# Retention RMS sum: the ones-matmul over squared outputs moved from fp32 to a high/low float32r pair

A Trainium2 kernel in raw Bass, reviewed for correctness before it was run.

## The reference

~~~python
import jax, jax.numpy as jnp
from jax import lax
import numpy as np
D_MODEL = 1024
BATCH = 1
SEQ = 512
DEPTH = 2
DIL_GROUPS = ((128, 1), (512, 4), (2048, 16))
N_GROUPS = 3
A_HEADS = 8
A_HEAD_DIM = 64
A_WIDTH = N_GROUPS * A_HEADS * A_HEAD_DIM
A_OUT = A_HEADS * A_HEAD_DIM
ROT_DIM = A_HEAD_DIM // 4
ROPE_THETA = 500000.0
ATT_BLOCK = 128
NEG_INF = -1e30
R_HEADS = 4
R_KEY_DIM = 128
R_VAL_DIM = 256
R_QK = R_HEADS * R_KEY_DIM
R_V = R_HEADS * R_VAL_DIM
R_CHUNK = 128
R_ROT_BASE = 10000.0
D_FF = 4 * D_MODEL
NORM_EPS = 1e-6
_SIZES = (A_WIDTH, A_WIDTH, A_WIDTH, R_QK, R_QK, R_V, R_V, D_MODEL, D_MODEL)
D_IN = sum(_SIZES)
SPLIT_POINTS = tuple(sum(_SIZES[:i + 1]) for i in range(len(_SIZES) - 1))
kernel_name = "dilated_attn_retention_gated_hybrid"
def rmsnorm(x, g):
    xf = x.astype(jnp.float32)
    y = xf * lax.rsqrt(jnp.mean(xf * xf, axis=-1, keepdims=True) + NORM_EPS)
    return (y * g.astype(jnp.float32)).astype(x.dtype)
def rotary(x, pos, rot_dim, base):
    half = rot_dim // 2
    inv = 1.0 / (base ** (jnp.arange(half, dtype=jnp.float32) / half))
    ang = pos.astype(jnp.float32)[:, None] * inv[None, :]
    cos = jnp.cos(ang)[None, :, None, :]
    sin = jnp.sin(ang)[None, :, None, :]
    xr = x[..., :rot_dim].astype(jnp.float32)
    x1, x2 = xr[..., :half], xr[..., half:]
    rot = jnp.concatenate([x1 * cos - x2 * sin, x1 * sin + x2 * cos], axis=-1).astype(x.dtype)
    return jnp.concatenate([rot, x[..., rot_dim:]], axis=-1)
def dilated_group_attention(q, k, v, window, dilation):
    b, s, h, dh = q.shape
    span = dilation * ATT_BLOCK
    L = -(-s // span) * span
    n_sub = L // dilation
    nb = n_sub // ATT_BLOCK
    reach = window // dilation
    def to_blocks(t):
        t = jnp.pad(t, ((0, 0), (0, L - s), (0, 0), (0, 0)))
        t = t.reshape(b, n_sub, dilation, h, dh).transpose(0, 2, 3, 1, 4)
        return t.reshape(b, dilation, h, nb, ATT_BLOCK, dh)
    def with_prev(t):
        prev = jnp.pad(t, ((0, 0), (0, 0), (0, 0), (1, 0), (0, 0), (0, 0)))[:, :, :, :-1]
        return jnp.concatenate([prev, t], axis=-2)
    qb, kb, vb = to_blocks(q), to_blocks(k), to_blocks(v)
    kk, vv = with_prev(kb), with_prev(vb)
    scores = jnp.einsum('brhnqd,brhnkd->brhnqk', qb, kk).astype(jnp.float32) * (dh ** -0.5)
    qi = jnp.arange(ATT_BLOCK)[:, None]
    kj = jnp.arange(2 * ATT_BLOCK)[None, :]
    dist = qi + ATT_BLOCK - kj
    band = (dist >= 0) & (dist <= reach)
    blk = jnp.arange(nb)[:, None, None]
    mask = band[None] & ((blk > 0) | (kj >= ATT_BLOCK)[None])
    scores = jnp.where(mask, scores, NEG_INF)
    m = jnp.max(scores, axis=-1, keepdims=True)
    p = jnp.exp(scores - m)
    den = jnp.sum(p, axis=-1, keepdims=True)
    out = jnp.einsum('brhnqk,brhnkd->brhnqd', (p / den).astype(v.dtype), vv)
    lse = (m + jnp.log(den))[..., 0]
    def from_blocks(t):
        rest = t.shape[5:]
        t = t.reshape((b, dilation, h, n_sub) + rest)
        t = jnp.moveaxis(t, 3, 1)
        return t.reshape((b, L, h) + rest)[:, :s]
    return from_blocks(out), from_blocks(lse)
def retention(q, k, v):
    b, s, h, dk = q.shape
    dv = v.shape[-1]
    nc = s // R_CHUNK
    C = R_CHUNK
    lg = jnp.log1p(-(2.0 ** (-5.0 - jnp.arange(h, dtype=jnp.float32))))
    def chunks(t, d):
        return t.astype(jnp.float32).reshape(b, nc, C, h, d).transpose(0, 3, 1, 2, 4)
    qc = chunks(q, dk)
    kc = chunks(k, dk) * (dk ** -0.5)
    vc = chunks(v, dv)
    idx = jnp.arange(C, dtype=jnp.float32)
    diff = idx[:, None] - idx[None, :]
    decay = jnp.where(diff >= 0, jnp.exp(diff[None] * lg[:, None, None]), 0.0)
    zeta = jnp.exp((C - 1 - idx)[None, :] * lg[:, None])
    xi = jnp.exp((idx + 1)[None, :] * lg[:, None])
    chunk_decay = jnp.exp(C * lg)[None, :, None, None]
    inner_s = jnp.einsum('bhncd,bhnmd->bhncm', qc, kc) * decay[None, :, None]
    inner = jnp.einsum('bhncm,bhnme->bhnce', inner_s, vc)
    kv = jnp.einsum('bhncd,bhnce->bhnde', kc * zeta[None, :, None, :, None], vc)
    def step(state, kv_i):
        return state * chunk_decay + kv_i, state
    _, prev_states = lax.scan(step, jnp.zeros((b, h, dk, dv), jnp.float32), jnp.moveaxis(kv, 2, 0))
    prev_states = jnp.moveaxis(prev_states, 0, 2)
    cross = jnp.einsum('bhncd,bhnde->bhnce', qc * xi[None, :, None, :, None], prev_states)
    out = inner + cross
    return out.transpose(0, 2, 3, 1, 4).reshape(b, s, h, dv)
def hybrid_layer(x, g_mix, w_in, w_a, w_b, w_o, g_ffn, w_up, w_down):
    b, s, _ = x.shape
    pos = jnp.arange(s)
    hn = rmsnorm(x, g_mix)
    proj = hn @ w_in
    qa, ka, va, qr, kr, vr, gr, ga, gb = jnp.split(proj, SPLIT_POINTS, axis=-1)
    def heads_a(t):
        return t.reshape(b, s, N_GROUPS * A_HEADS, A_HEAD_DIM)
    qa = rotary(heads_a(qa), pos, ROT_DIM, ROPE_THETA).reshape(b, s, N_GROUPS, A_HEADS, A_HEAD_DIM)
    ka = rotary(heads_a(ka), pos, ROT_DIM, ROPE_THETA).reshape(b, s, N_GROUPS, A_HEADS, A_HEAD_DIM)
    va = va.reshape(b, s, N_GROUPS, A_HEADS, A_HEAD_DIM)
    outs, lses = [], []
    for gi, (window, dilation) in enumerate(DIL_GROUPS):
        o, l = dilated_group_attention(qa[:, :, gi], ka[:, :, gi], va[:, :, gi], window, dilation)
        outs.append(o.astype(jnp.float32))
        lses.append(l)
    wts = jax.nn.softmax(jnp.stack(lses, axis=0), axis=0)
    y_a = jnp.sum(wts[..., None] * jnp.stack(outs, axis=0), axis=0).astype(x.dtype)
    y_a = y_a.reshape(b, s, A_OUT) @ w_a
    qr = rotary(qr.reshape(b, s, R_HEADS, R_KEY_DIM), pos, R_KEY_DIM, R_ROT_BASE)
    kr = rotary(kr.reshape(b, s, R_HEADS, R_KEY_DIM), pos, R_KEY_DIM, R_ROT_BASE)
    ret = retention(qr, kr, vr.reshape(b, s, R_HEADS, R_VAL_DIM))
    ret = ret * lax.rsqrt(jnp.mean(ret * ret, axis=-1, keepdims=True) + NORM_EPS)
    y_b = (jax.nn.silu(gr.astype(jnp.float32)) * ret.reshape(b, s, R_V)).astype(x.dtype) @ w_b
    merged = jax.nn.sigmoid(ga) * y_a + jax.nn.sigmoid(gb) * y_b
    x = x + merged @ w_o
    h2 = rmsnorm(x, g_ffn)
    x = x + jnp.square(jax.nn.relu(h2 @ w_up)) @ w_down
    return x
def setup_inputs(seed: int = 0) -> dict:
    key = jax.random.key(seed)
    ks = jax.random.split(key, 10)
    f32 = jnp.float32
    def w(k, shape, fan_in):
        return jax.random.normal(k, shape, f32) * (fan_in ** -0.5)
    def gain(k, shape):
        return 1.0 + 0.05 * jax.random.normal(k, shape, f32)
    return {
        "x": jax.random.normal(ks[0], (BATCH, SEQ, D_MODEL), f32),
        "mix_norm": gain(ks[1], (DEPTH, D_MODEL)),
        "w_in": w(ks[2], (DEPTH, D_MODEL, D_IN), D_MODEL),
        "w_a": w(ks[3], (DEPTH, A_OUT, D_MODEL), A_OUT),
        "w_b": w(ks[4], (DEPTH, R_V, D_MODEL), R_V),
        "w_o": w(ks[5], (DEPTH, D_MODEL, D_MODEL), D_MODEL),
        "ffn_norm": gain(ks[6], (DEPTH, D_MODEL)),
        "w_up": w(ks[7], (DEPTH, D_MODEL, D_FF), D_MODEL),
        "w_down": w(ks[8], (DEPTH, D_FF, D_MODEL), D_FF),
        "final_norm": gain(ks[9], (D_MODEL,)),
    }
def reference(x, mix_norm, w_in, w_a, w_b, w_o, ffn_norm, w_up, w_down, final_norm):
    for layer in range(DEPTH):
        x = hybrid_layer(x, mix_norm[layer], w_in[layer], w_a[layer], w_b[layer], w_o[layer],
                         ffn_norm[layer], w_up[layer], w_down[layer])
    return rmsnorm(x, final_norm)
_drawn_inputs = setup_inputs
def setup_inputs(seed=0):
    import zlib
    import numpy as np
    out = dict(_drawn_inputs(seed))
    spreads = {}
    factors = {}
    for name, (base, spread) in spreads.items():
        noise = np.random.default_rng([zlib.crc32(name.encode()), seed]).standard_normal(out[name].shape)
        drawn = base * np.exp(spread * noise) if base else spread * noise
        out[name] = __import__('jax').numpy.asarray(drawn.astype(out[name].dtype))
    for name, factor in factors.items():
        out[name] = (out[name] * factor).astype(out[name].dtype)
    return out
~~~

## The kernel before

This version passed the check below.

Parts that the change does not touch are left out, as marked.

~~~python
from contextlib import ExitStack
import concourse.bass as bass
from concourse import mybir
P = 128
F32 = mybir.dt.float32
F32R = mybir.dt.float32r
BF16 = mybir.dt.bfloat16
ALU = mybir.AluOpType
ACT = mybir.ActivationFunctionType
EPS = 1e-6
HALVES = (slice(0, 1024), slice(1024, 2048))
SHUFFLE = [(i + 8 if i < 8 else i - 8) if i < 16 else i for i in range(32)]
UNIT_CREDIT = 4
MM_CREDIT = 4
BANK_CREDIT = 1
def trunk(nc, a):
    S = a["x"].shape[1]
    D = a["x"].shape[2]
    DEPTH = a["w_in"].shape[0]
    KT = D // P
    TB = S // P
    FF = a["w_up"].shape[2]
    GROUPS, PAIRS = 3, 4
    DH = 64
    A_W = GROUPS * PAIRS * P
    HEADS = 2 * PAIRS
    RH, RV = 4, 256
    AW = PAIRS * P
    KA = AW // P
    CH = FF // D
    COL_QR = 3 * A_W
    COL_VR = COL_QR + 2 * RH * P
    COL_GR = COL_VR + RH * RV
    COL_GA = COL_GR + RH * RV
    COL_GB = COL_GA + D
    V_U, P_U, G_U, O_U, M_U = 2, 6, 4, 2, 8
    V0 = 0
    P0 = V0 + GROUPS * V_U
    G0 = P0 + PAIRS * P_U
    O0 = G0 + 4 * G_U
    M0 = O0 + 2 * O_U
    LU = M0 + CH * M_U
    LQ = LU - P0
    with ExitStack() as ctx:
        def sb(name, shape, dt):
            return ctx.enter_context(nc.sbuf_tensor(name, shape, dt))
        def ps(name, cols):
            return ctx.enter_context(nc.psum_tensor(name, [P, cols], F32))
        def sem(name):
            return ctx.enter_context(nc.semaphore(name))
        ident = sb("ident", [P, P], F32)
        ones = sb("ones", [P, P], F32)
        inv_d = sb("inv_d", [P, 1], F32)
        gains = sb("gains", [P, 2 * DEPTH + 1, KT], F32)
        gain = sb("gain", [P, 2, KT], F32)
        std = sb("std", [P, TB], F32)
        rstd = sb("rstd", [P, 2 * TB], F32)
        eps = sb("eps", [P, 1], F32)
        stats = sb("stats", [P, 2 * TB, 2, 2], F32)
        other = sb("other", [P, TB, 2, 2], F32)
        shares = sb("shares", [P, P], F32)
        share = shares[:, 0:16].rearrange("p (w h b) -> p b w h", w=2, h=2)
        least = sb("least", [P, TB, 2], F32)
        tick = sb("tick", [P, 1], F32)
        warm = sb("warm", [P, 1], F32)
        fill = -(-(-nc.sbuf_base // 32) * 32) % 128
        if fill:
            sb("fill", [P, fill // 4], F32)
        x = sb("x", [P, KT, S], F32)
        h_hi = sb("h_hi", [P, KT, S], F32R)
        h_lo = sb("h_lo", [P, KT, S], F32R)
# ... lines 72 to 76 left out
        rstd_all = sb("rstd_all", [P, S], F32)
        decay = sb("decay", [P, S], F32)
        mask = sb("mask", [P, S], F32)
        zone0 = -(-nc.sbuf_base // 128) * 128
        top = {}
        def at(scope, name, shape, dt):
            off = top.get(scope, zone0)
            n = 2 if dt == BF16 else 4
            for d in shape[1:]:
                n *= d
            top[scope] = off + -(-n // 32) * 32
            return nc.alloc_sbuf_tensor_at(name, shape, dt, offset=off)
        z = at("P", "z", [P, KT, S], F32)
        y = at("P", "y", [P, KA, S], F32)
        U = at("P", "U", [P, 2, S], F32)
        spread_share = at("P", "spread_share", [P, 2, S], F32)
        vA = at("P", "vA", [P, TB, A_W], F32)
        qk = at("P", "qk", [P, 2 * GROUPS, S], F32)
        qkR = at("P", "qkR", [P, 2, S], F32)
        vR = at("P", "vR", [P, TB, RV], F32)
        ST = at("P", "ST", [P, sum(range(1, TB + 1)) * P], F32)
        prob = at("P", "prob", [P, 2, S], F32)
        probT = at("P", "probT", [P, 2, 2, S], F32)
        rot = at("P", "rot", [P, S], F32)
        swp = at("P", "swp", [P, S], F32)
        rcos = at("P", "rcos", [P, S], F32)
        silu = at("P", "silu", [P, 2, S], F32)
        rows = decay[0:2 * 2 * TB, 0:P]
        m_hi = at("G", "m_hi", [P, KT, S], F32R)
        m_lo = at("G", "m_lo", [P, KT, S], F32R)
        z_hi = at("G", "z_hi", [P, KT, S], F32R)
        z_lo = at("G", "z_lo", [P, KT, S], F32R)
        pad = top["G"]
        y_hi = at("G", "y_hi", [P, KA, S], F32R)
        y_lo = at("G", "y_lo", [P, KA, S], F32R)
        sB = at("G", "sB", [P, 2, S], F32)
        top["G"] += 9216
        sA = at("G", "sA", [P, 2, S], F32)
        u_hi, u_lo = z_hi, z_lo
        top["N"] = pad
        ssum = at("N", "ssum", [P, S], F32)
        sq = at("N", "sq", [P, 2, S], F32)
        diag = at("N", "diag", [P, TB, P], F32)
        hn = at("N", "hn", [P, 2, S], F32)
        relu = at("N", "relu", [P, 2, S], F32)
        relu2 = at("N", "relu2", [P, 2, S], F32)
        gdiag = at("N", "gdiag", [P, KT, P], F32)
        x_nat = at("X", "x_nat", [P, TB, D], F32)
        stage = at("Y", "stage", [P, TB, D], F32)
        for k_, v_ in top.items():
            assert v_ <= nc.sbuf_usable_end, (k_, v_, nc.sbuf_usable_end)
        pj = [ps(f"pj{i}", S) for i in range(2)]
        sc = ps("sc", 2 * S)
        pt = ps("pt", 2 * S)
        yo = ps("yo", S)
        rb = ps("rb", S)
        sigR = [qkR[:, 0, :], prob[:, 0, :]]
        sqR = [qkR[:, 1, :], prob[:, 1, :]]
        root = prob[:, 1, :]
        xbank = [sc[:, 0:S], sc[:, S:2 * S], pt[:, 0:S], pt[:, S:2 * S], yo[:], rb[:], pj[0][:], pj[1][:]]
        fbank = [xbank[0:2], xbank[2:4], xbank[6:8], xbank[0:2]]
        vbank = xbank[0:4]
# ... lines 139 to 185 left out
        share_exp = sem("share_exp")
        share_step = sem("share_step")
        share_done = sem("share_done")
        rows_turned = sem("rows_turned")
        rows_out = sem("rows_out")
        rows_sent = sem("rows_sent")
        share_in = sem("share_in")
        u_scaled = sem("u_scaled")
        y_done = sem("y_done")
        y_hi_done = sem("y_hi_done")
        y_ready = sem("y_ready")
        decay_in = sem("decay_in")
        st_mm = sem("st_mm")
        st_out = sem("st_out")
        ret_mm = sem("ret_mm")
        ret_sq = sem("ret_sq")
        ret_out = sem("ret_out")
        ret_sum = sem("ret_sum")
        ret_mean = sem("ret_mean")
        ret_std = sem("ret_std")
        ret_rstd = sem("ret_rstd")
        ret_scaled = sem("ret_scaled")
        z_done = sem("z_done")
        g_sigmoid = sem("g_sigmoid")
        silu_done = sem("silu_done")
        gate_sigmoid = sem("gate_sigmoid")
        relu_scaled = sem("relu_scaled")
        split_hi = sem("split_hi")
        split_done = sem("split_done")
        merged = sem("merged")
        m_hi_done = sem("m_hi_done")
        m_ready = sem("m_ready")
        relu2_done = sem("relu2_done")
        u_hi_done = sem("u_hi_done")
        u_ready = sem("u_ready")
        gdiag_done = sem("gdiag_done")
        f_turned = sem("f_turned")
# ... lines 223 to 225 left out
        ST_ORDER = (0, 1, 3, 2)
        ST_BANK = (0, 0, 0, S - P)
# ... lines 228 to 241 left out
        rstd_scratch = nc.dram_tensor("rstd_scratch", [S, 1], F32, kind="Internal").ap()
        scratch = nc.dram_tensor("stats_scratch", [S, 2 * 2], F32, kind="Internal").ap()
        row_scratch = nc.dram_tensor("row_scratch", [2 * 2, S], F32, kind="Internal").ap()
        @block.sync
        def _(sp):
# ... lines 247 to 268 left out
            with sp.Fori(0, DEPTH) as l:
# ... lines 270 to 275 left out
                def residues_of_rstd():
                    sp.wait_ge(rstd_done, l + 1)
                    sp.dma_start(rstd_scratch.rearrange("(b p) c -> p b c", p=P), rstd[:, 0:TB].unsqueeze(2),
                                 allow_slow_non_contiguous=True).then_inc(rstd_sent, 16)
                    sp.wait_ge(rstd_sent, l * 16 + 16)
                    sp.dma_start(rstd[:, TB:2 * TB], rstd_scratch.rearrange("(p r) c -> p (r c)", r=TB)).then_inc(rstd_res, 16)
# ... lines 282 to 315 left out
                with sp.Fori(0, PAIRS - 1) as i:
                    J = l * PAIRS + i
# ... lines 318 to 326 left out
                def gates(p, exchanges=None):
# ... lines 328 to 335 left out
                    half_unit(n + 3, w_a_u[l], p)
                gates(0, True)
                with sp.Fori(1, 4) as p:
                    gates(p)
# ... lines 340 to 359 left out
        def _(act):
            act.wait_ge(const_set, 4)
            nc.scalar.dma_start(gains[:], a["gains"]).then_inc(gains_in, 16)
            nc.scalar.copy(warm[:], eps[:])
            def hi_halves(n, s):
                for i, c in enumerate(HALVES):
                    act.wait_ge(landed[i], n * 16 + 16)
                    nc.scalar.copy(w_hi[s][:, c], raw[:, c]).then_inc(hi_done, 1)
            def ahead(l, base, per, i, u):
                n = l * LU + base + i * per + u + 1
# ... lines 370 to 373 left out
            def square_and_split(J, k):
# ... lines 375 to 377 left out
                act.wait_ge(hn_done, J * KT + k + 1)
                nc.scalar.copy(h_hi[:, k, :], hn[:, k % 2, :]).then_inc(h_hi_done, 1)
            def rms(i):
                act.wait_ge(mean_done, i + 1)
                nc.scalar.activation(std[:], rb[:, 0:TB], ACT.Sqrt, bias=eps[:]).then_inc(std_done, 1)
            def x_copy(k):
                act.wait_ge(x_turned, k + 1)
                nc.scalar.copy(x[:, k, :], xbank[k]).then_inc(x_init, 1)
            def x_split(k):
                act.wait_ge(x_init, k + 1)
# ... lines 388 to 400 left out
            with act.Fori(0, DEPTH) as l:
# ... lines 402 to 407 left out
                def rot_in(i, u, o):
# ... lines 409 to 411 left out
                    if u < GROUPS:
                        nc.scalar.copy(rot[:], pj[o][:]).then_inc(bank_free[o], 1)
                    else:
                        nc.scalar.copy(rot[:], pj[o][:])
                        nc.scalar.copy(swp[0:64, :], pj[o][64:128, :])
                        nc.scalar.copy(swp[64:128, :], pj[o][0:64, :]).then_inc(bank_free[o], 1)
                def exp(J, j):
                    for hh in range(2):
# ... lines 420 to 425 left out
                def probT_out(J, j):
# ... lines 427 to 429 left out
                    c = slice(keys(0, j).start, S)
                    nc.scalar.copy(probT[:, j % 2, :, c], pt[:].rearrange("p (h s) -> p h s", h=2)[:, :, c]).then_inc(att_probT, 1)
                def share_power(J):
                    act.wait_ge(share_diff, J * 3 + 3)
                    nc.scalar.activation(shares[:, 0:16], shares[:, 0:16], ACT.Exp).then_inc(share_exp, 1)
                def rows_copy(J):
                    act.wait_ge(rows_turned, J + 1)
                    nc.scalar.copy(rows, yo[0:2 * 2 * TB, 0:P]).then_inc(rows_out, 1)
                def vR_out(i, o):
                    act.wait_ge(mm_done, (l * LU + P0 + i * P_U + 4) * 2 + o + 1 + MM_CREDIT)
                    if o == 0:
                        act.wait_ge(ret_mm, (l * PAIRS + i) * 2 + 1 + 1)
                    for half in range(2):
                        b = 2 * o + half
                        mm = nc.scalar.activation(vR[:, b, :], pj[o][:, half * RV:(half + 1) * RV], ACT.Copy,
                                                  scale=rstd[:, b:b + 1])
                    mm.then_inc(bank_free[o], 1)
                def ret_square(J, e):
                    act.wait_ge(ret_out, J * 2 + e + 1)
                    nc.scalar.activation(sqR[e], rb[:], ACT.Square).then_inc(ret_sq, 1)
                def gate_sig(i, o):
                    act.wait_ge(bank_free[o], banks(l, P0, P_U, i, 6) + BANK_CREDIT)
                    nc.scalar.activation(sigR[o], silu[:, o, :], ACT.Sigmoid).then_inc(g_sigmoid, 1)
                def ret_root(J):
                    act.wait_ge(ret_mean, J + 1)
                    nc.scalar.activation(root, rb[:], ACT.Sqrt, bias=eps[:], scale=1.0 / RV).then_inc(ret_std, 1)
                def attend(i):
                    J = l * PAIRS + i
                    ahead(l, P0, P_U, i, 3)
                    rot_in(i, 3, 0)
                    rot_in(i, 3, 1)
                    exp(J, 0)
                    ahead(l, P0, P_U, i, 4)
                    probT_out(J, 0)
                    exp(J, 1)
                    vR_out(i, 0)
                    probT_out(J, 1)
                    exp(J, 2)
                    vR_out(i, 1)
                    ahead(l, P0, P_U, i, 5)
                    probT_out(J, 2)
                    exp(J, 3)
                    gate_sig(i, 0)
                    probT_out(J, 3)
                for u in range(GROUPS):
                    ahead(l, P0, P_U, 0, u)
                    rot_in(0, u, 0)
                    rot_in(0, u, 1)
                with act.Fori(0, PAIRS - 1) as i:
                    J = l * PAIRS + i
                    attend(i)
                    ahead(l, P0, P_U, i + 1, 0)
                    ret_square(J, 0)
                    gate_sig(i, 1)
                    share_power(J)
                    ret_square(J, 1)
                    rot_in(i + 1, 0, 0)
                    ret_root(J)
                    rows_copy(J)
                    rot_in(i + 1, 0, 1)
                    ahead(l, P0, P_U, i + 1, 1)
                    rot_in(i + 1, 1, 0)
                    rot_in(i + 1, 1, 1)
                    ahead(l, P0, P_U, i + 1, 2)
                    rot_in(i + 1, 2, 0)
                    rot_in(i + 1, 2, 1)
                attend(PAIRS - 1)
                ahead(l, G0, G_U, 0, 0)
                last = l * PAIRS + PAIRS - 1
                ret_square(last, 0)
                gate_sig(PAIRS - 1, 1)
                share_power(last)
                ret_square(last, 1)
                def split_z(ks):
                    for k in ks:
                        nc.scalar.copy(z_hi[:, k, :], z[:, k, :]).then_inc(split_hi, 1)
                def gate(p, u, o):
                    act.wait_ge(bank_free[o], l * LQ + G0 - P0 + p * G_U + u + 1 + BANK_CREDIT)
                    dst = (sA, sB)[u]
                    nc.scalar.activation(dst[:, o, :], dst[:, o, :], ACT.Sigmoid).then_inc(gate_sigmoid, 1)
                def y_split(j):
                    act.wait_ge(y_done, l * PAIRS + j + 1 + 1)
                    nc.scalar.copy(y_hi[:, j, :], y[:, j, :]).then_inc(y_hi_done, 1)
                gate(0, 0, 0)
                act.wait_ge(z_done, l * KT + KT - 2)
                split_z(range(0, 6))
                ret_root(last)
                rows_copy(last)
                gate(0, 0, 1)
                ahead(l, G0, G_U, 0, 1)
                act.wait_ge(z_done, l * KT + KT)
                split_z(range(6, 8))
# ... lines 522 to 544 left out
                def u_split(c, u, o):
                    t = 2 * u + o if u < 8 else 8 + o
                    act.wait_ge(relu2_done, (l * CH + c) * 8 + t + 1)
                    nc.scalar.copy(u_hi[:, t % 8, :], relu2[:, o, :]).then_inc(u_hi_done, 1)
                def up(c, u):
                    ahead(l, M0, M_U, c, u)
# ... lines 551 to 578 left out
        def _(pool):
            nc.gpsimd.memset(ones[:], 1.0).then_inc(const_set, 1)
            nc.gpsimd.memset(inv_d[:], 1.0 / D).then_inc(const_set, 1)
            nc.gpsimd.memset(eps[:], EPS).then_inc(const_set, 1)
            nc.gpsimd.memset(shares[:], 0.0).then_inc(const_set, 1)
            with pool.Fori(0, DEPTH) as l:
                with pool.Fori(0, PAIRS) as i:
                    J = l * PAIRS + i
# ... lines 587 to 595 left out
        def _(dve):
# ... lines 597 to 606 left out
            def lo(n, s):
                for i, c in enumerate(HALVES):
                    dve.wait_ge(hi_done, n * 2 + i + 1)
                    nc.vector.tensor_tensor(w_lo[s][:, c], raw[:, c], w_hi[s][:, c],
                                            ALU.subtract).then_inc(lo_done, 1)
            def scale_and_split(J, k, g):
                if k >= 2:
# ... lines 614 to 623 left out
                nc.vector.tensor_tensor(h_lo[:, k, :], hn[:, k % 2, :], h_hi[:, k, :],
                                        ALU.subtract).then_inc(h_ready, 1)
            def rms(i):
                dve.wait_ge(std_done, i + 1)
# ... lines 628 to 633 left out
            def rms_spread(l):
                dve.wait_ge(spread_done, l + 1)
                nc.vector.tensor_copy(rstd_all[:], rb[:]).then_inc(rstd_all_done, 1)
                dve.wait_ge(rstd_all_done, 2 * l + 1)
            def rms_squared(l):
                dve.wait_ge(total_done, l + 1)
                nc.vector.tensor_scalar(rstd_all[:], rb[:], 1.0 / D, EPS, ALU.mult, ALU.add).then_inc(mean_sq, 1)
                dve.wait_ge(mean_sq, l + 1)
                nc.vector.reciprocal(rstd_all[:], rstd_all[:]).then_inc(rstd_all_done, 1)
# ... lines 643 to 652 left out
            with dve.Fori(0, DEPTH) as l:
# ... lines 654 to 678 left out
                def rotary(i, u, o):
                    t = 2 * u + o
                    J = l * PAIRS + i
# ... lines 682 to 721 left out
                def shares_begin(J):
# ... lines 723 to 725 left out
                    dve.wait_ge(share_diff, J * 3 + 1)
                    nc.vector.tensor_tensor(share[:, :, 0, :], least[:], own[:, :, 0, :], ALU.subtract).then_inc(share_diff, 1)
                    nc.vector.tensor_tensor(share[:, :, 1, :], least[:], res[:, :, 0, :], ALU.subtract).then_inc(share_diff, 1)
                def shares_end(J):
                    own, res = stats[:, 0:TB], other[:]
# ... lines 731 to 744 left out
                def y_sum(i):
                    J = l * PAIRS + i
# ... lines 747 to 753 left out
                def st_decayed(J, j):
                    dve.wait_ge(st_mm, J * TB + (1, 3, 4, 3)[j])
                    w = S - j * P
                    if j == 0:
                        dve.wait_ge(decay_in, J * 16 + 16)
                    nc.vector.tensor_tensor(ST[:, st0[j]:st0[j] + w], rb[:, ST_BANK[j]:ST_BANK[j] + w], decay[:, 0:w],
                                            ALU.mult).then_inc(st_out, 1)
                def z_of(i, e):
                    return z[:, bass.ds(2 * i + e, 1), :].rearrange("p k s -> p (k s)")
                def ret_copy(i, e):
                    dve.wait_ge(ret_mm, (l * PAIRS + i) * 2 + e + 1 + 2)
                    nc.vector.tensor_scalar(z_of(i, e), rb[:], 1.0, None, ALU.mult).then_inc(ret_out, 1)
                def gate_scale(i, o):
                    dve.wait_ge(mm_done, (l * LU + P0 + i * P_U + 5) * 2 + o + 1 + MM_CREDIT)
                    nc.vector.tensor_tensor(silu[:, o, :], pj[o][:], rstd_all[:], ALU.mult).then_inc(bank_free[o], 1)
                def silu_gate(J, o):
                    dve.wait_ge(g_sigmoid, J * 2 + o + 1)
                    nc.vector.tensor_tensor(silu[:, o, :], silu[:, o, :], sigR[o], ALU.mult).then_inc(silu_done, 1)
                def ret_add(J):
                    dve.wait_ge(ret_sq, J * 2 + 2)
                    nc.vector.tensor_tensor(sqR[0], sqR[1], sqR[0], ALU.add).then_inc(ret_sum, 1)
                def ret_inverse(J):
                    dve.wait_ge(ret_std, J + 1 + 1)
                    nc.vector.reciprocal(root, root).then_inc(ret_rstd, 1)
                def ret_scale(i, e):
                    J = l * PAIRS + i
                    if e == 0:
                        dve.wait_ge(ret_rstd, J + 1)
                    dve.wait_ge(silu_done, J * 2 + e + 1)
                    nc.vector.tensor_tensor(silu[:, e, :], silu[:, e, :], root, ALU.mult).then_inc(ret_scaled, 1)
                    dve.wait_ge(ret_scaled, J * 2 + e + 1)
                    nc.vector.tensor_tensor(z_of(i, e), z_of(i, e), silu[:, e, :], ALU.mult).then_inc(z_done, 1)
                def attend(i):
                    J = l * PAIRS + i
                    n = l * LU + P0 + i * P_U
                    lo(n + 4, 0)
                    rotary(i, 3, 0)
                    masked(J, 0)
                    rotary(i, 3, 1)
                    lo(n + 5, 1)
                    masked(J, 1)
                    st_decayed(J, 0)
                    masked(J, 2)
                    st_decayed(J, 1)
                    st_decayed(J, 3)
                    lo(n + 6, 0)
                    masked(J, 3)
                    st_decayed(J, 2)
                    u_copy(J, 0)
                    gate_scale(i, 0)
                    ret_copy(i, 0)
                    gate_scale(i, 1)
                    silu_gate(J, 0)
                    lo(n + 7, 1)
                    silu_gate(J, 1)
                    shares_begin(J)
                    ret_copy(i, 1)
                    u_copy(J, 1)
                    ret_add(J)
                    shares_end(J)
                for u in range(GROUPS):
                    lo(l * LU + P0 + u + 1, (u + 1) % 2)
                    rotary(0, u, 0)
                    rotary(0, u, 1)
                with dve.Fori(0, PAIRS - 1) as i:
                    J = l * PAIRS + i
                    n = l * LU + P0 + i * P_U
                    attend(i)
                    rotary(i + 1, 0, 0)
                    rotary(i + 1, 0, 1)
                    ret_inverse(J)
                    lo(n + 8, 0)
                    ret_scale(i, 0)
                    rotary(i + 1, 1, 0)
                    ret_scale(i, 1)
                    rotary(i + 1, 1, 1)
                    lo(n + 9, 1)
                    y_sum(i)
                    rotary(i + 1, 2, 0)
                    rotary(i + 1, 2, 1)
                attend(PAIRS - 1)
                def split_z(ks):
                    for k in ks:
                        dve.wait_ge(split_hi, l * KT + k + 1)
                        nc.vector.tensor_tensor(z_lo[:, k, :], z[:, k, :], z_hi[:, k, :],
                                                ALU.subtract).then_inc(split_done, 1)
                def y_split(j):
                    dve.wait_ge(y_hi_done, l * PAIRS + j + 1)
                    nc.vector.tensor_tensor(y_lo[:, j, :], y[:, j, :], y_hi[:, j, :],
                                            ALU.subtract).then_inc(y_ready, 1)
                def gate(p, u, o):
                    dve.wait_ge(mm_done, (l * LU + G0 + p * G_U + u) * 2 + o + 1 + MM_CREDIT)
# ... lines 846 to 848 left out
                def merge(p):
                    J = l * 4 + p
# ... lines 851 to 863 left out
                    for o in range(2):
# ... lines 865 to 871 left out
                        dve.wait_ge(m_hi_done, J * 2 + o + 1)
                        nc.vector.tensor_tensor(ml, sA[:, o, :], mh, ALU.subtract).then_inc(m_ready, 1)
                g0 = l * LU + G0
                last = l * PAIRS + PAIRS - 1
                gate(0, 0, 0)
                split_z(range(0, 6))
                gate(0, 0, 1)
                ret_inverse(last)
                lo(g0 + 2, 0)
                gate(0, 1, 0)
# ... lines 882 to 907 left out
                def relu_square(c, u, o):
# ... lines 909 to 915 left out
                    nc.vector.tensor_tensor(u_lo[:, t % 8, :], relu2[:, o, :], u_hi[:, t % 8, :],
                                            ALU.subtract).then_inc(u_ready, 1)
                lo(l * LU + M0 + 1, 1)
                for k in range(KT):
# ... lines 920 to 949 left out
        def _(pe):
# ... lines 951 to 954 left out
            for k in range(KT):
                if k % (KT // 2) == 0:
                    pe.wait_ge(x_in[k // (KT // 2)], 16)
                for b in range(TB):
                    last = nc.tensor.transpose(xbank[k][:, b * P:(b + 1) * P], x_nat[:, b, k * P:(k + 1) * P],
                                               ident[:])
                last.then_inc(x_turned, 1)
            pe.wait_ge(x_init, TB)
            def mean(J):
# ... lines 964 to 967 left out
            def total(l):
                pe.wait_ge(sum_done, (2 * l + 2) * (KT - 1))
                nc.tensor.matmul(rb[:], ones[:], ssum[:], start=True, stop=True).then_inc(total_done, 1)
            def spread(l):
                pe.wait_ge(diag_done, l + 1)
# ... lines 973 to 975 left out
            def weights(n, half=1):
                pe.wait_ge(lo_done, n * 2 + half + 1 + UNIT_CREDIT)
            def three(out, s, wc, acts, first, last):
                nc.tensor.matmul(out, w_hi[s][:, wc], acts[0], start=first, stop=False)
                nc.tensor.matmul(out, w_hi[s][:, wc], acts[1], start=False, stop=False)
                return nc.tensor.matmul(out, w_lo[s][:, wc], acts[0], start=False, stop=last)
            def tile_half(s, o, acts, ks, kt=KT, ready=None, by_tile=False):
                for k in ks:
                    if ready:
# ... lines 985 to 1004 left out
            for l in range(DEPTH):
                def values_half(g, u):
                    for kk in range(4):
# ... lines 1008 to 1013 left out
                        for b in range(TB):
# ... lines 1015 to 1018 left out
                            else:
                                hh, hl = by_residue(h_hi[:, k, :])[:, b], by_residue(h_lo[:, k, :])[:, b]
                            nc.tensor.matmul(vbank[b], hh, w_hi[u][:, w], start=(k == 0), stop=False)
                            nc.tensor.matmul(vbank[b], hh, w_lo[u][:, w], start=False, stop=False)
                            mm = nc.tensor.matmul(vbank[b], hl, w_hi[u][:, w], start=False, stop=(k == KT - 1))
                            if k == KT - 1 and b < TB - 1:
                                mm.then_inc(v_done, 1)
# ... lines 1026 to 1035 left out
                def queries_keys(i, behind=(None, None)):
                    for u in range(GROUPS):
                        for o in range(2):
                            pe.wait_ge(bank_free[o], l * LQ + i * P_U + u + BANK_CREDIT)
                            weights(l * LU + P0 + i * P_U + u, o)
                            tile_half(u % 2, o, h, range(KT), by_tile=True)
                            if u == 0 and behind[o]:
                                behind[o]()
                def scores(J, j):
# ... lines 1045 to 1051 left out
                    for g, to, k in ((0, c, own), (1, slice(2 * P, 3 * P), Q), (2, slice(3 * P, 4 * P), Q)):
                        for hh in range(2):
                            part = slice(hh * DH, hh * DH + DH)
                            mm = nc.tensor.matmul(sc[:, hh * S + to.start:hh * S + to.stop], qk[part, 2 * g, Q],
                                                  qk[part, 2 * g + 1, k], start=True, stop=True)
                    mm.then_inc(att_qk, 1)
                def turn(J, j):
# ... lines 1059 to 1061 left out
                    for hh in range(2):
                        for b in range(keys(0, j).start // P, 4):
                            mm = nc.tensor.transpose(pt[:, hh * S + b * P:hh * S + (b + 1) * P],
                                                     prob[:, hh, b * P:(b + 1) * P], ident[:])
                    mm.then_inc(att_turned, 1)
                def values(i, jj):
                    J = l * PAIRS + i
# ... lines 1069 to 1072 left out
                    for j in (2 * jj, 2 * jj + 1):
                        for side in range(2):
                            at_ = (j % 2) * 2 * P + side * P
                            terms = [(0, 0, j - 1), (1, 0, j)][0 if j else 1:] if side == 0 else [(2, 1, j), (3, 2, j)]
                            for t, (blk, g, vb) in enumerate(terms):
                                for hh in range(2):
                                    part = slice(hh * DH, hh * DH + DH)
                                    w = g * AW + i * P + hh * DH
                                    mm = nc.tensor.matmul(yo[part, at_:at_ + P], vA[:, vb, w:w + DH],
                                                          probT[:, j % 2, hh, blk * P:(blk + 1) * P],
                                                          start=(t == 0), stop=(t == len(terms) - 1))
                    mm.then_inc(att_pv, 1)
                def st(i, j):
                    J = l * PAIRS + i
# ... lines 1087 to 1092 left out
                    at_, w = ST_BANK[j], S - j * P
                    nc.tensor.matmul(rb[:, at_:at_ + w], qkR[:, 1, j * P:(j + 1) * P], qkR[:, 0, j * P:S],
                                     start=True, stop=True).then_inc(st_mm, 1)
                def ret(i, e):
                    J = l * PAIRS + i
                    if e == 0:
                        pe.wait_ge(st_out, J * TB + TB + 1)
                        for o in range(2):
                            pe.wait_ge(bank_free[o], l * LQ + i * P_U + 5 + BANK_CREDIT)
                    else:
                        pe.wait_ge(ret_out, J * 2 + 1)
                        pe.wait_ge(ret_sq, J * 2 + 1)
                    for j in range(TB):
                        w = S - j * P
                        mm = nc.tensor.matmul(rb[:, j * P:S], vR[:, j, e * P:(e + 1) * P],
                                              ST[:, st0[j]:st0[j] + w], start=(j == 0), stop=(j == TB - 1))
                    mm.then_inc(ret_mm, 1)
                def ret_ones(J):
                    pe.wait_ge(ret_sum, J + 1)
                    pe.wait_ge(ret_out, J * 2 + 2)
                    nc.tensor.matmul(rb[:], ones[:], sqR[0], start=True, stop=True).then_inc(ret_mean, 1)
                def share_rows(J):
                    pe.wait_ge(share_done, J + 1)
                    nc.tensor.matmul(yo[:, 0:P], shares[:], ident[:], start=True, stop=True).then_inc(rows_turned, 1)
                def attend(i):
                    J = l * PAIRS + i
                    n = l * LU + P0 + i * P_U
                    q = l * LQ + i * P_U
                    for s in range(12):
                        u, o, half = 3 + s // 4, s // 2 % 2, s % 2
                        sl = u % 2
                        if s % 4 == 0:
                            weights(n + u, 1 if u == 4 else 0)
                        if s % 4 == (2 if u == 3 else 1) and u != 4:
                            weights(n + u, 1)
                        if half == 0:
                            pe.wait_ge(bank_free[o], q + u + BANK_CREDIT)
                        if u != 4:
                            tile_half(sl, o, h, range(4 * half, 4 * half + 4), by_tile=(u == 3))
                        else:
                            b = 2 * o + half
                            out = pj[o][:, half * RV:(half + 1) * RV]
                            for k in range(KT):
                                w = slice(k * 256, k * 256 + 256)
                                hh, hl = h_hi[:, k, b * P:(b + 1) * P], h_lo[:, k, b * P:(b + 1) * P]
                                nc.tensor.matmul(out, hh, w_hi[sl][:, w], start=(k == 0), stop=False)
                                nc.tensor.matmul(out, hh, w_lo[sl][:, w], start=False, stop=False)
                                mm = nc.tensor.matmul(out, hl, w_hi[sl][:, w], start=False, stop=(k == KT - 1))
                            if half == 1:
                                mm.then_inc(mm_done, 1)
# ... lines 1143 to 1169 left out
                for i in range(PAIRS - 1):
                    J = l * PAIRS + i
# ... lines 1172 to 1174 left out
                def gates(p, first=(None, None)):
# ... lines 1176 to 1180 left out
                    unit(n + 3, q + 3, 1, (y_hi, y_lo), KA, lambda k: pe.wait_ge(y_ready, l * PAIRS + k + 1))
                last = l * PAIRS + PAIRS - 1
                gates(0, (lambda: pair_end(PAIRS - 1), lambda: pair_mean(last)))
                for p in range(1, 4):
                    gates(p)
# ... lines 1186 to 1201 left out
            for b in range(TB):
# ... lines 1203 to 1207 left out
                for k in range(KT):
                    if b == 0 and k % 2 == 0:
                        for o in range(2):
                            pe.wait_ge(bank_free[o], DEPTH * LQ - KT // 2 + k // 2 + 1 + BANK_CREDIT)
                    mm = nc.tensor.matmul(fbank[b][k // TB][:, k % TB * P:(k % TB + 1) * P],
                                          x[:, k, b * P:(b + 1) * P], gdiag[:, k, :], start=True, stop=True)
                mm.then_inc(f_turned, 1)
def constants(S, D):
# ... lines 1216 to 1218 left out
    def tables(half, base):
        inv = (f(1.0) / (f(base) ** (np.arange(half, dtype=f) / f(half)))).astype(f)
        ang = (pos[None, :] * inv[:, None]).astype(f)
        return np.cos(ang).astype(f), np.sin(ang).astype(f)
    cosA, sinA = np.ones((P, S), f), np.zeros((P, S), f)
    c, s = tables(8, 500000.0)
    for h in (0, 64):
# ... lines 1226 to 1241 left out
_INS = ["x", "w_in", "w_a", "w_b", "w_o", "w_up", "w_down"]
def kernel(**inputs):
    import numpy as np
    import concourse.bacc as bacc
    from concourse.bass_utils import run_bass_kernel_spmd
    nc = bacc.Bacc("TRN2", target_bir_lowering=False, num_devices=1)
    arrays = {n: np.ascontiguousarray(inputs[n]) for n in _INS}
    shape = arrays["x"].shape
# ... lines 1250 to 1254 left out
    for name, v in arrays.items():
        feeds[f"in_{name}"] = v
        aps[name] = nc.dram_tensor(f"in_{name}", v.shape, mybir.dt.from_np(v.dtype), kind="ExternalInput").ap()
    aps["out"] = nc.dram_tensor("out_x", shape, F32, kind="ExternalOutput").ap()
# ... lines 1259 to 1262 left out
~~~

## The change

The mean-square of each retention head is formed by multiplying an all-ones matrix with the summed squares, which was one full-fp32 matmul. The change splits the summed squares into a float32r high part, written by ScalarE, and a float32r remainder, written by VectorE. Both are accumulated in PSUM with two float32r matmuls against a float32r view of the ones. The two halves reuse SBUF space whose sigmoid contents are already consumed, and two new semaphores carry the hand-offs, so precision stays close to fp32 without extra memory.

~~~diff
--- before.py
+++ after.py
@@ -48,9 +48,11 @@
             return ctx.enter_context(nc.psum_tensor(name, [P, cols], F32))
         def sem(name):
             return ctx.enter_context(nc.semaphore(name))
         ident = sb("ident", [P, P], F32)
+        ones_at = -(-nc.sbuf_base // 32) * 32
         ones = sb("ones", [P, P], F32)
+        ones_r = nc.alloc_sbuf_tensor_at("ones_r", [P, P], F32R, offset=ones_at)
         inv_d = sb("inv_d", [P, 1], F32)
         gains = sb("gains", [P, 2 * DEPTH + 1, KT], F32)
         gain = sb("gain", [P, 2, KT], F32)
         std = sb("std", [P, TB], F32)
@@ -91,18 +93,22 @@
         U = at("P", "U", [P, 2, S], F32)
         spread_share = at("P", "spread_share", [P, 2, S], F32)
         vA = at("P", "vA", [P, TB, A_W], F32)
         qk = at("P", "qk", [P, 2 * GROUPS, S], F32)
+        top["square_hi"] = top["P"]
         qkR = at("P", "qkR", [P, 2, S], F32)
         vR = at("P", "vR", [P, TB, RV], F32)
         ST = at("P", "ST", [P, sum(range(1, TB + 1)) * P], F32)
+        top["square_lo"] = top["P"]
         prob = at("P", "prob", [P, 2, S], F32)
         probT = at("P", "probT", [P, 2, 2, S], F32)
         rot = at("P", "rot", [P, S], F32)
         swp = at("P", "swp", [P, S], F32)
         rcos = at("P", "rcos", [P, S], F32)
         silu = at("P", "silu", [P, 2, S], F32)
         rows = decay[0:2 * 2 * TB, 0:P]
+        square_hi = at("square_hi", "square_hi", [P, S], F32R)
+        square_lo = at("square_lo", "square_lo", [P, S], F32R)
         m_hi = at("G", "m_hi", [P, KT, S], F32R)
         m_lo = at("G", "m_lo", [P, KT, S], F32R)
         z_hi = at("G", "z_hi", [P, KT, S], F32R)
         z_lo = at("G", "z_lo", [P, KT, S], F32R)
@@ -200,8 +206,10 @@
         ret_mm = sem("ret_mm")
         ret_sq = sem("ret_sq")
         ret_out = sem("ret_out")
         ret_sum = sem("ret_sum")
+        ret_sum_hi = sem("ret_sum_hi")
+        ret_sum_lo = sem("ret_sum_lo")
         ret_mean = sem("ret_mean")
         ret_std = sem("ret_std")
         ret_rstd = sem("ret_rstd")
         ret_scaled = sem("ret_scaled")
@@ -449,8 +457,11 @@
                     nc.scalar.activation(sqR[e], rb[:], ACT.Square).then_inc(ret_sq, 1)
                 def gate_sig(i, o):
                     act.wait_ge(bank_free[o], banks(l, P0, P_U, i, 6) + BANK_CREDIT)
                     nc.scalar.activation(sigR[o], silu[:, o, :], ACT.Sigmoid).then_inc(g_sigmoid, 1)
+                def ret_hi(J):
+                    act.wait_ge(ret_sum, J + 1)
+                    nc.scalar.copy(square_hi[:], sqR[0]).then_inc(ret_sum_hi, 1)
                 def ret_root(J):
                     act.wait_ge(ret_mean, J + 1)
                     nc.scalar.activation(root, rb[:], ACT.Sqrt, bias=eps[:], scale=1.0 / RV).then_inc(ret_std, 1)
                 def attend(i):
@@ -483,8 +494,9 @@
                     gate_sig(i, 1)
                     share_power(J)
                     ret_square(J, 1)
                     rot_in(i + 1, 0, 0)
+                    ret_hi(J)
                     ret_root(J)
                     rows_copy(J)
                     rot_in(i + 1, 0, 1)
                     ahead(l, P0, P_U, i + 1, 1)
@@ -499,8 +511,9 @@
                 ret_square(last, 0)
                 gate_sig(PAIRS - 1, 1)
                 share_power(last)
                 ret_square(last, 1)
+                ret_hi(last)
                 def split_z(ks):
                     for k in ks:
                         nc.scalar.copy(z_hi[:, k, :], z[:, k, :]).then_inc(split_hi, 1)
                 def gate(p, u, o):
@@ -771,8 +784,11 @@
                     nc.vector.tensor_tensor(silu[:, o, :], silu[:, o, :], sigR[o], ALU.mult).then_inc(silu_done, 1)
                 def ret_add(J):
                     dve.wait_ge(ret_sq, J * 2 + 2)
                     nc.vector.tensor_tensor(sqR[0], sqR[1], sqR[0], ALU.add).then_inc(ret_sum, 1)
+                def ret_lo(J):
+                    dve.wait_ge(ret_sum_hi, J + 1)
+                    nc.vector.tensor_tensor(square_lo[:], sqR[0], square_hi[:], ALU.subtract).then_inc(ret_sum_lo, 1)
                 def ret_inverse(J):
                     dve.wait_ge(ret_std, J + 1 + 1)
                     nc.vector.reciprocal(root, root).then_inc(ret_rstd, 1)
                 def ret_scale(i, e):
@@ -810,8 +826,9 @@
                     ret_copy(i, 1)
                     u_copy(J, 1)
                     ret_add(J)
                     shares_end(J)
+                    ret_lo(J)
                 for u in range(GROUPS):
                     lo(l * LU + P0 + u + 1, (u + 1) % 2)
                     rotary(0, u, 0)
                     rotary(0, u, 1)
@@ -1107,11 +1124,12 @@
                         mm = nc.tensor.matmul(rb[:, j * P:S], vR[:, j, e * P:(e + 1) * P],
                                               ST[:, st0[j]:st0[j] + w], start=(j == 0), stop=(j == TB - 1))
                     mm.then_inc(ret_mm, 1)
                 def ret_ones(J):
-                    pe.wait_ge(ret_sum, J + 1)
+                    pe.wait_ge(ret_sum_lo, J + 1)
                     pe.wait_ge(ret_out, J * 2 + 2)
-                    nc.tensor.matmul(rb[:], ones[:], sqR[0], start=True, stop=True).then_inc(ret_mean, 1)
+                    nc.tensor.matmul(rb[:], ones_r[:], square_hi[:], start=True, stop=False)
+                    nc.tensor.matmul(rb[:], ones_r[:], square_lo[:], start=False, stop=True).then_inc(ret_mean, 1)
                 def share_rows(J):
                     pe.wait_ge(share_done, J + 1)
                     nc.tensor.matmul(yo[:, 0:P], shares[:], ident[:], start=True, stop=True).then_inc(rows_turned, 1)
                 def attend(i):
~~~

## The check

The check is the build for the chip, then a run in the instruction-level simulator with its race detector on. The run must end, and the outputs must be finite and agree with the reference within bounds. The ways it can end:

A. it passes
B. a data race: two accesses to the same memory (SBUF, PSUM or DRAM) that nothing orders, a PSUM bank conflict among them
C. a semaphore race: a wait that different increments can meet, or an increment or clear that is not ordered with a wait and can change what the wait sees
D. deadlock or hang: instructions wait on each other for ever, whether the build finds the cycle, the simulator stops, or the run times out
E. NaN or inf turns up in an output or on the way
F. wrong values: finite, but they differ from the reference by more than the check allows
G. a read of memory that was never written or still holds another tile's data, or an access out of bounds
H. the build refuses the kernel: no space, an operand or instruction that the hardware rules do not allow, or a check of the builder such as low-precision accumulation
I. the chip stops the program with an error

## The review, before the run

**Addresses.** Relative to `zone0`, `qkR` spans 69632–73728 and `prob` spans 82944–87040. `square_hi` is therefore exactly `qkR[:, 0, :]` (`sigR[0]`), and `square_lo` is `prob[:, 0, :]` (`sigR[1]`). Neither overlaps `sqR[0]`, `sqR[1]` or `root`.

**`square_hi`, first use.** The old contents are read by VectorE in `silu_gate(J, 0)`, ahead of `ret_add` in the same stream. ScalarE overwrites them only after `act.wait_ge(ret_sum, J + 1)`. Safe.

**`square_lo`, first use.** `silu_gate(J, 1)` is the last reader, earlier on VectorE. `ret_lo` also waits `ret_sum_hi`, which follows `ret_sum`, so the read-after-write on `sqR[0]` is closed too.

**Reuse by the next pair.**
- `rotary(i + 1, 3, ·)` follows `ret_inverse(J)`, which waits `ret_std`. That follows `ret_mean`, so both matmul reads are done.
- `masked(J + 1, 0)`, which writes `prob` before `exp(J + 1, 0)` does, follows `ret_inverse(J)` on VectorE, which waits `ret_std`.

**Reuse in the gate phase.** This is the tightest aliasing.
- `y_hi` spans 65536–73728, so `y_hi[:, 2, :]` lies exactly on `square_hi`. The ScalarE code up to `split_z(range(6, 8))` already includes `ret_root(last)`, and no `y_split` call appears before it.
- `sB` spans 81920–86016 and covers `square_lo`. Its first writer, `gate(0, 1, 0)`, comes after `ret_inverse(last)`.
- `sA` (95232–99328) and `z_lo` (49152–65536) miss both regions.

**PSUM `rb`.** `ret_ones` keeps its `ret_out` wait. The old `ret_sum` ordering, including the ScalarE square reads, arrives through `ret_sum_lo`. The pair uses `start=True, stop=False` then `start=False, stop=True` over the same 512 columns of one bank, consecutively on TensorE, so the accumulate bits are right. Only the second matmul increments `ret_mean`, so it still rises once per pair.

**Semaphore counts.** `ret_hi` runs three times in the loop plus once for `last`. `ret_lo` sits in VectorE's `attend`, so it runs four times per layer. Each semaphore reaches 8 over two layers, and the waits are `J + 1` with no credit needed. Each has one incrementing engine, and the next increment is ordered behind the previous wait by the `ret_lo` or `ret_mean`/`ret_std` chain.

**Deadlock.** In the loop, ScalarE reaches `ret_hi(J)` after `rot_in(i + 1, 0, 0)`. That needs the first projection half, which TensorE issues before its `behind[0]` hook, and a rotary already finished in `attend(i)`. `shares_end(J)` needs `share_power(J)`, earlier on ScalarE. `ret_ones` then needs `ret_lo`. Nothing in this chain needs VectorE work after `ret_lo`. For `last`, `ret_hi` needs only `ret_add(last)`, so there is no cycle.

**Shapes and numerics.** A 128×128 float32r stationary with a 128×512 moving operand matches the existing projection matmuls. High plus remainder follows the `h_hi`/`h_lo` recipe, and 1.0 is exact in float32r, so the error stays near fp32.

**Least trust: `ones_r`.** It is the only float32r operand in the visible code with no writer under its own name; its bytes come from the fp32 `memset(ones[:], 1.0)`. `ident` takes 512 bytes just before, so `ones_at`, rounded to 32, should be the address `ones` receives. The existing `fill` calculation assumes the same rounding. `ones_r` ends where `ones` ends, and later allocations should not move. Ordering holds: ScalarE waits `const_set` 4, and `ret_sum_hi` and `ret_sum_lo` carry that to TensorE. The remaining risk is a builder rule that float32r inputs must come from a float32r-writing instruction, or one that objects to a tensor nobody writes. No such rule is stated in the documentation at hand, and the separate tensor makes a name-based producer check unlikely to fire.

Chances: A 71%, B 5%, C 2%, D 3%, E 2%, F 3%, G 4%, H 9%, I 1%.

Forecast: A.

## The result

The version read memory that it had not written, or went out of bounds.

~~~text
RuntimeError: Attempt to read data for sbuf tensor ones_r_49 (id: 8) accessed memory that's potentially conflicting with
  - ones (line 46, 
~~~

## The repair

A later version passed the same check. Against the failing version:

~~~diff
--- before.py
+++ after.py
@@ -43,21 +43,19 @@
     LQ = LU - P0
     with ExitStack() as ctx:
         def sb(name, shape, dt):
             return ctx.enter_context(nc.sbuf_tensor(name, shape, dt))
         def ps(name, cols):
             return ctx.enter_context(nc.psum_tensor(name, [P, cols], F32))
         def sem(name):
             return ctx.enter_context(nc.semaphore(name))
         ident = sb("ident", [P, P], F32)
-        ones_at = -(-nc.sbuf_base // 32) * 32
         ones = sb("ones", [P, P], F32)
-        ones_r = nc.alloc_sbuf_tensor_at("ones_r", [P, P], F32R, offset=ones_at)
         inv_d = sb("inv_d", [P, 1], F32)
         gains = sb("gains", [P, 2 * DEPTH + 1, KT], F32)
         gain = sb("gain", [P, 2, KT], F32)
         std = sb("std", [P, TB], F32)
         rstd = sb("rstd", [P, 2 * TB], F32)
         eps = sb("eps", [P, 1], F32)
         stats = sb("stats", [P, 2 * TB, 2, 2], F32)
         other = sb("other", [P, TB, 2, 2], F32)
         shares = sb("shares", [P, P], F32)
@@ -1121,20 +1119,20 @@
                         pe.wait_ge(ret_sq, J * 2 + 1)
                     for j in range(TB):
                         w = S - j * P
                         mm = nc.tensor.matmul(rb[:, j * P:S], vR[:, j, e * P:(e + 1) * P],
                                               ST[:, st0[j]:st0[j] + w], start=(j == 0), stop=(j == TB - 1))
                     mm.then_inc(ret_mm, 1)
                 def ret_ones(J):
                     pe.wait_ge(ret_sum_lo, J + 1)
                     pe.wait_ge(ret_out, J * 2 + 2)
-                    nc.tensor.matmul(rb[:], ones_r[:], square_hi[:], start=True, stop=False)
-                    nc.tensor.matmul(rb[:], ones_r[:], square_lo[:], start=False, stop=True).then_inc(ret_mean, 1)
+                    nc.tensor.matmul(rb[:], ones[:].bitcast(F32R), square_hi[:], start=True, stop=False)
+                    nc.tensor.matmul(rb[:], ones[:].bitcast(F32R), square_lo[:], start=False, stop=True).then_inc(ret_mean, 1)
                 def share_rows(J):
                     pe.wait_ge(share_done, J + 1)
                     nc.tensor.matmul(yo[:, 0:P], shares[:], ident[:], start=True, stop=True).then_inc(rows_turned, 1)
                 def attend(i):
                     J = l * PAIRS + i
                     n = l * LU + P0 + i * P_U
                     q = l * LQ + i * P_U
                     for s in range(12):
                         u, o, half = 3 + s // 4, s // 2 % 2, s % 2
~~~

## Which parts matter

Each of these was run through the same check:

- only the part of the repair at lines 1130 to 1131 (from `nc.tensor.matmul(rb[:], ones_r[:], square_hi[:], start=True, stop=Fals`) of the failing version: passed the check

## Why

**The fault.** The change gives the same SBUF bytes two tensor names. `ones = sb("ones", [P, P], F32)` is the first. `ones_r = nc.alloc_sbuf_tensor_at("ones_r", [P, P], F32R, offset=ones_at)` is laid over it, with `ones_at` computed just before `ones` is allocated.

Only one line printed writes those bytes, and it uses the first name: `nc.gpsimd.memset(ones[:], 1.0).then_inc(const_set, 1)`. Nothing printed writes through `ones_r`. The two matmuls in `ret_ones` then read through the second name:

- `nc.tensor.matmul(rb[:], ones_r[:], square_hi[:], start=True, stop=False)`
- `nc.tensor.matmul(rb[:], ones_r[:], square_lo[:], start=False, stop=True).then_inc(ret_mean, 1)`

**How the message comes about.** After the memset the bytes belong to `ones`. A read through `ones_r` finds bytes that `ones_r` never wrote and another tensor still holds. The message names both sides: a read for `ones_r_49`, conflicting with `ones (line 46, `. Line 46 is the `return` inside `sb`, through which `ones` was allocated. The `square_hi` matmul is the first such read in code order.

The semaphores do not matter here. ScalarE starts with `act.wait_ge(const_set, 4)`, and TensorE reaches `ret_ones` through `ret_sum_lo`, which follows `ret_sum_hi` from ScalarE. The memset is therefore ordered before the read. What is missing is a write under the reader's name.

**Why the other overlays pass.** The kernel overlays much of its SBUF with `at(...)`, and the new `square_hi` and `square_lo` lie over `qkR[:, 0, :]` and `prob[:, 0, :]`. Each is written under its own name before it is read: `nc.scalar.copy(square_hi[:], sqR[0])` and the subtract into `square_lo[:]`. Those bytes change owner at the write. Both tensors are unchanged in the repaired version, which passed, so overlaying as such is not refused.

**What the repair does.** The two matmul lines now read `ones[:].bitcast(F32R)`. This is a view of the tensor that was written, with the dtype changed for the operand, so the reader and the writer have the same name. The run of this part alone (lines 1130 to 1131) passed with `ones_at` and `ones_r` still in the kernel. Those two lines are the whole cure.

Deleting `ones_at` and `ones_r` is clean-up: an overlay that nobody reads or writes does no harm in the check. It does remove an address worked out by hand, which would be wrong if the allocator's rounding changed.

**Cure or silence.** If `ones_r` lies exactly on `ones`, the repair reads the same bytes with the same dtype, and only the name under which they are read changes. The repair also drops the reliance on `ones_at` matching the allocator, so it is better than merely quiet.

**Not settled.** The message is cut off, so it may list further tensors after `ones`. It shows that the two overlap, but not that their start addresses are equal. `ident` takes 512 bytes per partition, so the arithmetic agrees if `sb` rounds to 32 as `ones_at` does. Writing 1.0 through `ones_r` itself before the read should also satisfy the check, but `ones` would then lose those bytes for its fp32 users such as `total`; not run.

## On a chip

Probably only the checker objects: the Trainium skill's page "SBUF — State Buffer" describes an engine operand as a start address with steps and counts, so the chip knows no tensor names and would read the 1.0 values the ordered memset left there. This rests on that page and on `ones_at` equalling the address of `ones`, which the arithmetic suggests; no chip run is shown.

## The review in hindsight

The review found the place and very nearly the cause: `ones_r` is "the only float32r operand in the visible code with no writer under its own name". It then chose A and gave G 4%.

The step that went wrong is "the separate tensor makes a name-based producer check unlikely to fire". The reverse holds: a separate tensor is what makes the read conflict, because the simulator refuses a matmul's read of bytes that still belong to another tensor. The review framed the risk as a builder rule, about float32r producers or about a tensor nobody writes, and did not ask who owns the bytes when the matmul runs.

The code shows the answer before any run. `memset(ones[:], 1.0)` is the one writer printed, `ones_r[:]` is read twice, and the new overlays `square_hi` and `square_lo`, by contrast, are written under their own names first.

The checks of the reuse of `square_hi` and `square_lo`, of the counts and of the order agree with the passing part run, which kept all of those lines.

## What to carry to other kernels

When a change places a second tensor over the bytes of another, list for each name its writes and its reads, and for each read the name that last wrote the bytes. An overlay that a matmul reads under a name that never wrote it is refused in this simulator, even if the bytes are valid and the semaphores order everything. To read the bytes of a tensor written by `memset`, as `ones` is here, under another dtype, bitcast that tensor, and check that its values hold in that dtype, as 1.0 did here in the passing run; keep separate overlays for data written afresh under the new name.
